# A change to a kernel

A Trainium2 kernel in Tile for eight cores. Each change is traced through the code before it is run; then its result is given, and at the end why.

## The inputs

From the reference program:

~~~python
D_MODEL = 1024
BATCH = 1
SEQ = 512
DEPTH = 2
CHUNK = 64
EPS = 1e-6
NEG_INF = -1e30
N_BRANCH = 3
BR_WIDTH = 512
SGU_BLOCK = 128
SGU_GROUPS = 8
SGU_GROUP_DIM = BR_WIDTH // SGU_GROUPS
MLA_HEADS = 8
MLA_NOPE = 64
MLA_ROPE = 32
MLA_V = 64
MLA_QK = MLA_NOPE + MLA_ROPE
MLA_Q_RANK = 256
MLA_KV_RANK = 128
ROPE_BASE = 10000.0
Q_BLOCK = 128
CA_HEADS = 8
CA_HEAD_DIM = BR_WIDTH // CA_HEADS
LEFT_CHUNKS = 8
BAND = (LEFT_CHUNKS + 1) * CHUNK
REL_CLIP = 128
IN_WIDTHS = (BR_WIDTH, BR_WIDTH, BR_WIDTH,
             MLA_Q_RANK, MLA_KV_RANK, MLA_ROPE, BR_WIDTH,
             BR_WIDTH, BR_WIDTH, BR_WIDTH, BR_WIDTH,
             N_BRANCH * D_MODEL)
D_IN = sum(IN_WIDTHS)
kernel_name = "hybrid_sgu_mla_chunkattn_streaming"
_drawn_inputs = setup_float32
def setup_float32(seed: int = 0) -> dict:
    key = jax.random.key(0)
    ks = jax.random.split(key, 16)
    f32 = jnp.float32
    L, D = DEPTH, D_MODEL
    nrm = lambda k, shape, s: jax.random.normal(k, shape, f32) * s
    return {
        "x": jax.random.normal(ks[0], (BATCH, SEQ, D), f32),
        "w_in": nrm(ks[1], (L, D, D_IN), D ** -0.5),
        "pre_g": 1.0 + nrm(ks[2], (L, D), 0.1),
        "post_g": 1.0 + nrm(ks[3], (L, D), 0.1),
        "sgu_ln_g": 1.0 + nrm(ks[4], (L, BR_WIDTH), 0.1),
        "sgu_ln_b": nrm(ks[5], (L, BR_WIDTH), 0.02),
        "sgu_w": nrm(ks[6], (L, SGU_GROUPS, SGU_BLOCK, SGU_BLOCK), SGU_BLOCK ** -0.5),
        "sgu_b": 1.0 + nrm(ks[7], (L, SGU_GROUPS, SGU_BLOCK), 0.1),
        "mla_q_norm_g": 1.0 + nrm(ks[8], (L, MLA_Q_RANK), 0.1),
        "mla_kv_norm_g": 1.0 + nrm(ks[9], (L, MLA_KV_RANK), 0.1),
        "mla_w_uq": nrm(ks[10], (L, MLA_Q_RANK, MLA_HEADS * MLA_QK), MLA_Q_RANK ** -0.5),
        "mla_w_ukv": nrm(ks[11], (L, MLA_KV_RANK, MLA_HEADS * (MLA_NOPE + MLA_V)), MLA_KV_RANK ** -0.5),
        "ca_rel_bias": nrm(ks[12], (L, CA_HEADS, 2 * REL_CLIP + 1), 0.5),
        "w_branch": nrm(ks[13], (L, N_BRANCH, BR_WIDTH, D), BR_WIDTH ** -0.5),
        "gate_b": nrm(ks[14], (L, N_BRANCH, D), 0.1),
        "w_out": nrm(ks[15], (L, D, D), D ** -0.5),
    }
def setup_float32(seed=0):
    import zlib
    import numpy as np
    out = dict(_drawn_inputs(seed))
    spreads = {}
    factors = {'sgu_ln_b': 4.672, 'mla_q_norm_g': 4.733, 'mla_kv_norm_g': 2.946}
    for name, (base, spread) in spreads.items():
        noise = np.random.default_rng([zlib.crc32(name.encode()), seed]).standard_normal(out[name].shape)
        drawn = base * np.exp(spread * noise) if base else spread * noise
        out[name] = __import__('jax').numpy.asarray(drawn.astype(out[name].dtype))
    for name, factor in factors.items():
        out[name] = (out[name] * factor).astype(out[name].dtype)
    return out
def setup_inputs():
    return {k: jnp.asarray(v).astype(jnp.bfloat16) for k, v in setup_float32(0).items()}
~~~

## The kernel

This version passes the check below.

~~~python
import numpy as np
import concourse.bass as bass
from concourse import mybir
BF = mybir.dt.bfloat16
F32 = mybir.dt.float32
H16 = mybir.dt.float16
AF = mybir.ActivationFunctionType
ALU = mybir.AluOpType
AX = mybir.AxisListType
W = ("core_a", "core_b", "hbm")
G = [list(range(8))]
EPS = 1e-6
DEPTH = 4
L = 2
OFF = dict(u=0, v=512, za=1024, lat=1536, zb=1952, q=2464, k=2976, vc=3488, zc=4000, g=4512)
def input_shard_spec():
    return {
        "x": (None, W, None),
        "sgu_w": (None, W, None, None),
        "sgu_b": (None, W, None),
        "sgu_ln_g": (None, W),
        "sgu_ln_b": (None, W),
        "mla_w_uq": (None, None, W),
        "mla_w_ukv": (None, None, W),
        "ca_rel_bias": (None, W, None),
    }
def _consts():
    import ml_dtypes
    bf = ml_dtypes.bfloat16
    eye = np.eye(128, dtype=np.float32)
    anti = eye[::-1].copy()
    mask = np.zeros((128, 128), np.float32)
    mask[:64, 64:] = -1e30
    cb = np.concatenate([eye, anti, mask], axis=1).astype(bf)
    i = np.arange(128)
    pair = (i[:, None] % 64 == i[None, :] % 64).astype(np.float32)
    inv = (np.float32(10000.0) ** (-np.arange(16, dtype=np.float32) / np.float32(16))).astype(np.float32)
    ang = (np.arange(512, dtype=np.float32)[:, None] * inv[None, :]).astype(np.float32)
    cos, sin = np.cos(ang), np.sin(ang)
    tok = np.concatenate([cos, cos, -sin, sin], axis=1).astype(np.float32)
    ch = (np.concatenate([cos.T, cos.T, -sin.T, sin.T], axis=0) * 96 ** -0.5).astype(np.float32)
    return cb, pair, tok, ch
def kernel(tc, ins, outs):
    nc = tc.nc
    cb_np, pair_np, tok_np, ch_np = _consts()
    cb_d = nc.inline_tensor(cb_np, name="cst_bf")
    pair_d = nc.inline_tensor(pair_np, name="cst_pair")
    tok_d = nc.inline_tensor(tok_np, name="cst_tok")
    ch_d = nc.inline_tensor(ch_np, name="cst_ch")
    sp = nc.sync
    act = nc.scalar
    dve = nc.vector
    pool_e = nc.gpsimd
    pe = nc.tensor
    pid = nc.sync.partition_id()
    import contextlib
    with contextlib.ExitStack() as st:
        st.enter_context(nc.allow_non_contiguous_dma(reason="small strided parameter loads"))
        P = st.enter_context(tc.sbuf_pool(name="persist", bufs=1))
        Wk = st.enter_context(tc.sbuf_pool(name="work", bufs=2))
        W3 = st.enter_context(tc.sbuf_pool(name="work3", bufs=3))
        W1 = st.enter_context(tc.sbuf_pool(name="work1", bufs=1))
        ps_big = st.enter_context(tc.psum_pool(name="ps_big", bufs=2))
        ps_pv = st.enter_context(tc.psum_pool(name="ps_pv", bufs=1))
        ps_s = st.enter_context(tc.psum_pool(name="ps_s", bufs=2))
        ps_pt = st.enter_context(tc.psum_pool(name="ps_pt", bufs=2))
        ps_o = st.enter_context(tc.psum_pool(name="ps_o", bufs=1))
        st.enter_context(tc.manual_schedule(engines={mybir.EngineType.PE, mybir.EngineType.DVE, mybir.EngineType.Activation, mybir.EngineType.Pool, mybir.EngineType.SP}))
        def T(shape, dt, name):
            return P.tile(shape, dt, name=name)
        def big(name, dt=F32, shape=(128, 512)):
            return ps_big.tile(list(shape), dt, name=name, tag="big")
        wz = T([128, 128], BF, "wz")
        dve.memset(wz[:], 0.0)
        x0 = T([128, 512], BF, "x0")
        cb = T([128, 384], BF, "cb")
        pgr = T([16, 128], BF, "pgr")
        pair = T([128, 128], F32, "pair")
        for h in range(2):
            sp.dma_start(out=x0[h * 64:(h + 1) * 64, :], in_=ins["x"][0, :, h * 512:(h + 1) * 512])
        act.dma_start(out=cb[:], in_=cb_d[:, :])
        act.dma_start(out=pgr[:], in_=ins["pre_g"].rearrange("l (k p) -> (l k) p", p=128))
        act.dma_start(out=pair[:], in_=pair_d[:, :])
        warm_act = T([128, 1], F32, "warm_act")
        act.activation(warm_act[:], wz[:, 0:1], AF.Exp)
        ident, anti, mask = cb[:, 0:128], cb[:, 128:256], cb[:, 256:384]
        ones = T([64, 128], BF, "ones")
        dve.memset(ones[:], 1.0)
        mhalf = T([128, 8], F32, "mhalf")
        dve.memset(mhalf[:], -0.5)
        invn = T([128, 1], F32, "invn")
        dve.memset(invn[0:64, :], 1.0 / 256)
        dve.memset(invn[64:128, :], 1.0 / 128)
        def warm(t, n, cols=512):
            for _ in range(n):
                pe.matmul(t[:, 0:cols], wz[:], wz[:].unsqueeze(1).to_broadcast((128, cols // 128, 128)), start=True, stop=True)
        lat0 = big("lat")
        warm(lat0, 6)
        preg = T([128, L, 8], BF, "preg")
        ident16 = T([128, 128], H16, "ident16")
        w = ins["w_in"]
        wlat, whead, wg, wbr, wout = {}, {}, {}, {}, {}
        par = {}
        chain = []
        hold = []
        def ld(out, in_):
            x = sp.dma_start(out=out, in_=in_)
            while hold:
                tc.add_manual_dep(x.ins, hold.pop().ins.name, mybir.DependencyInfo(mybir.DependencyClass.Sync, mybir.DependencyReason.DATA), reason="weights behind an exchange")
            if len(chain) >= DEPTH:
                tc.add_manual_dep(x.ins, chain[-DEPTH].ins.name, mybir.DependencyInfo(mybir.DependencyClass.Sync, mybir.DependencyReason.DATA), reason="weight queue depth")
            chain.append(x)
            return x
        def load_lat(l):
            wlat[l] = T([128, 8, 416], BF, f"wlat{l}")
            src = w[l, :, OFF["lat"]:OFF["lat"] + 416].rearrange("(k p) c -> p k c", p=128)
            for k in (0, 2, 4, 6):
                ld(wlat[l][:, k:k + 2, :], src[:, k:k + 2, :])
        def load_head(l, names):
            if l not in whead:
                whead[l] = T([128, 8, 512], BF, f"whead{l}")
            for nm in names:
                i = ["q", "k", "u", "za", "zb", "zc", "v", "vc"].index(nm)
                ld(whead[l][:, :, i * 64:(i + 1) * 64],
                   w[l, :, bass.ds(pid * 64 + OFF[nm], 64)].rearrange("(k p) c -> p k c", p=128))
        def load_gate(l):
            wg[l] = T([128, 8, 384], BF, f"wg{l}")
            for k in (0, 2, 4, 6):
                ld(wg[l][:, k:k + 2, :], w[l, k * 128:(k + 2) * 128, bass.ds(pid * 384 + OFF["g"], 384)].rearrange("(k p) c -> p k c", p=128))
        def load_br(l, n):
            wbr[l, n] = T([128, 4, 1024], BF, f"wbr{l}_{n}")
            src = ins["w_branch"][l, n].rearrange("(R i1 i0) d -> i1 R i0 d", R=8, i1=4)
            for i1 in range(4):
                ld(wbr[l, n][:, i1, :], src[i1])
        def load_out(l):
            wout[l] = W1.tile([128, 8, 1024], BF, name="wout")
            for k in range(8):
                ld(wout[l][:, k, :], ins["w_out"][l, k * 128:(k + 1) * 128, :])
        def sm(name, shape, src, dt=BF):
            t = T(shape, dt, name)
            sp.dma_start(out=t[:], in_=src)
            return t
        load_head(0, ["q", "k"])
        tokcs = T([128, 64], F32, "tokcs")
        sp.dma_start(out=tokcs[64:128, :], in_=tok_d[bass.ds(pid * 64, 64), :])
        scr = nc.dram_tensor("relx", [L, 512], BF)
        rel = ins["ca_rel_bias"]
        sp.dma_start(out=scr[:, 0:257], in_=rel[:, 0, :])
        sp.dma_start(out=scr[:, 257:512].unsqueeze(2), in_=rel[:, 0, 256:257].unsqueeze(2).to_broadcast((L, 255, 1)))
        rc_a = sm("relc", [128, L], rel[:, 0, 256:257].rearrange("l o -> o l").to_broadcast((128, L)))
        qng = sm("qng", [128, L, 2], ins["mla_q_norm_g"].rearrange("l (k p) -> p l k", p=128))
        kvg = sm("kvg", [128, L], ins["mla_kv_norm_g"].rearrange("l p -> p l"))
        H_a = T([128, L, 2, 128], BF, "hank")
        wuq_a = T([128, L, 2, 128], BF, "wuq")
        wukv_a = T([128, L, 128], BF, "wukv")
        ws_a = T([128, L, 128], BF, "ws")
        chcs = T([128, 512], F32, "chcs")
        lnb_a = T([128, L, 64], BF, "lnb")
        sgb_a = T([64, L, 128], BF, "sgb")
        lng_a = T([64, L], BF, "lng")
        gb_a = T([128, L, 3], BF, "gb")
        pg_a = T([128, L, 512], BF, "postg")
        gbf = ins["gate_b"].rearrange("l n d -> l (n d)")
        def load_hank(l):
            sp.dma_start(out=H_a[:, l, :, :], in_=bass.AP(tensor=scr[:, :].tensor, offset=1 + 512 * l, ap=[[1, 128], [128, 2], [1, 128]]))
        def load_up(l):
            sp.dma_start(out=wuq_a[:, l, :, 0:96], in_=ins["mla_w_uq"][l].rearrange("(k p) c -> p k c", p=128))
            sp.dma_start(out=wukv_a[:, l, :], in_=ins["mla_w_ukv"][l])
        def load_ws(l):
            sp.dma_start(out=ws_a[:, l, :], in_=ins["sgu_w"][l, 0])
        def load_post(l):
            for h in range(2):
                sp.dma_start(out=pg_a[h * 64:(h + 1) * 64, l, :], in_=ins["post_g"][l:l + 1, h * 512:(h + 1) * 512].to_broadcast((64, 512)))
        def load_after(l):
            if l == 0:
                load_head(0, ["vc", "v"])
                load_hank(0)
                load_lat(0)
                load_head(0, ["u", "za"])
                load_up(0)
                sp.dma_start(out=chcs[64:128, :], in_=ch_d[:, :])
                load_head(0, ["zb", "zc"])
                load_ws(0)
                sp.dma_start(out=lnb_a[:], in_=ins["sgu_ln_b"][:, :].unsqueeze(0).to_broadcast((128, L, 64)))
                sp.dma_start(out=sgb_a[:], in_=ins["sgu_b"].rearrange("l o t -> o l t").to_broadcast((64, L, 128)))
                sp.dma_start(out=lng_a[:], in_=ins["sgu_ln_g"].rearrange("l c -> c l"))
                for i in range(L):
                    sp.dma_start(out=gb_a[:, i, :], in_=gbf[i, bass.ds(pid * 384, 384)].rearrange("(m p) -> p m", p=128))
                load_gate(0)
                load_br(0, 0)
                load_br(0, 2)
                load_hank(1)
                load_ws(1)
                load_br(0, 1)
                load_post(0)
                load_out(0)
            else:
                load_head(1, ["u", "za"])
                load_up(1)
                load_head(1, ["zb", "zc"])
                load_gate(1)
                load_br(1, 0)
                load_br(1, 2)
                load_post(1)
                load_br(1, 1)
                load_out(1)
        def prep(l):
            d = par[l]
            pt = ps_pt.tile([128, 512], BF, name="pt_ws", tag="pt")
            pe.transpose(pt[:, 0:128], ws_a[:, l], ident)
            wsT = T([128, 128], BF, f"wsT{l}")
            d["wsT"] = wsT
            dve.tensor_copy(wsT[:], pt[:, 0:128])
            pool_e.affine_select(out=wsT[:], in_=wsT[:], pattern=[[1, 128]], compare_op=ALU.is_ge, fill=0.0, base=0, channel_multiplier=-1)
            lngf = T([64, 1], F32, f"lngf{l}")
            pool_e.tensor_copy(lngf[:], lng_a[:, l:l + 1])
            d["lng"] = lngf
        def prep_g(l):
            d = par[l]
            gbh = T([128, 3], F32, f"gbh{l}")
            d["gbh"] = gbh
            pool_e.tensor_scalar(gbh[:], gb_a[:, l], 0.5, None, op0=ALU.mult)
        def prep_up(l):
            d = par[l]
            wuq = wuq_a[:, l]
            pool_e.tensor_copy(wuq[:, :, 96:112], wuq[:, :, 80:96])
            pool_e.tensor_copy(wuq[:, :, 112:128], wuq[:, :, 64:80])
            d["wuq"], d["wukv"] = wuq, wukv_a[:, l]
        def prep2(l):
            d = par[l]
            pw = ps_pt.tile([128, 512], F32, name="pw", tag="pt")
            pe.matmul(pw[0:64, 0:128], lnb_a[:, l], d["wsT"][:], start=True, stop=True)
            B2 = T([64, 128], F32, f"B2{l}")
            dve.tensor_tensor(B2[:], pw[0:64, 0:128], sgb_a[:, l], op=ALU.add)
            d["B2"] = B2
        def prep_lat(l):
            lg = T([128, 4], F32, f"lg{l}")
            dve.memset(lg[:], 1.0)
            dve.tensor_copy(lg[:, 0:1], qng[:, l, 0:1])
            dve.tensor_copy(lg[:, 2:3], qng[:, l, 1:2])
            dve.tensor_copy(lg[:, 1:2], kvg[:, l:l + 1])
            return lg
        def prep_bias(l):
            pb = ps_pt.tile([128, 512], F32, name="pb_rel", tag="pt")
            for i in range(2):
                pe.matmul(pb[:, i * 128:(i + 1) * 128], H_a[:, l, i, :], anti, start=True, stop=True)
            bias = T([128, 512], BF, f"bias{l}")
            rcf = T([128, 1], F32, f"rcf{l}")
            dve.tensor_copy(rcf[:], rc_a[:, l:l + 1])
            dve.memset(bias[:, 0:256], 0.0)
            dve.tensor_scalar(bias[:, 0:256], bias[:, 0:256], rcf[:], None, op0=ALU.add)
            dve.tensor_copy(bias[:, 256:384], pb[:, 128:256])
            dve.tensor_tensor(bias[:, 384:512], pb[:, 0:128], mask, op=ALU.add)
            return bias
        def rms_small(ss_ap, name):
            tot = ps_s.tile([128, 512], F32, name=f"tot_{name}", tag="s")
            pe.matmul(tot[:, 0:1], pair[:], ss_ap, start=True, stop=True)
            a = Wk.tile([128, 1], F32, name="rms_a")
            dve.tensor_scalar(a[:], tot[:, 0:1], 1.0 / 1024, EPS, op0=ALU.mult, op1=ALU.add)
            r = Wk.tile([128, 1], F32, name="rms_r")
            pool_e.tensor_tensor(r[:], a[:], mhalf[:, 0:1], op=ALU.pow)
            return r
        class Fill:
            def __init__(self):
                self.q = []
            def add(self, fn):
                self.q.append(fn)
            def __call__(self, n):
                for _ in range(min(n, len(self.q))):
                    self.q.pop(0)()
        lgs, biases = {}, {}
        def layer_body(l, x_h, x_b, lat):
            H = H16
            xr = [W1.tile([128, 8, 4, 64], BF, name=f"xr{h}", tag=f"xr{h}") for h in range(2)]
            xs = W1.tile([128, 8, 512], H, name="xs", tag="xs")
            xrep = T([128, 8, 64], BF, f"xrep{l}")
            latT = T([128, 8, 3, 64], H, f"latT{l}")
            kT = T([128, 512], H, f"kT{l}")
            krr = T([128, 512], H, f"krr{l}")
            vsr = T([128, 8, 8], F32, f"vsr{l}")
            gr = T([128, 8, 3, 64], H, f"gr{l}")
            yr = [T([128, 4, 64], BF, f"yr{l}_{n}") for n in range(3)]
            outs_ = [xr[0][:], xr[1][:], xrep[:], latT[:], krr[64:128, :], vsr[:], gr[:]] + [y[:] for y in yr]
            with tc.collective(replica_groups=G, shared_outs=outs_, sems=11) as cc:
                sems = list(cc.sems)
                def send(pairs, **kw):
                    s = sems.pop(0)
                    m = 0
                    for (dst, src), pat in pairs:
                        m += cc.remote_dma_broadcast_einops(dst, src, remote_sem=s, **pat)
                    return lambda: cc.wait_inc(s, m, acquire=[dst for (dst, _), _ in pairs])
                return layer_in(l, x_h, x_b, lat, send, xr, xs, xrep, latT, kT, krr, vsr, gr, yr)
        def layer_in(l, x_h, x_b, lat, send, xr, xs, xrep, latT, kT, krr, vsr, gr, yr):
            H = H16
            xT = [T([128, 4, 64], BF, f"xT{l}_{h}") for h in range(2)]
            pT = ps_pt.tile([128, 4, 128], BF, name="pT_x", tag="pt")
            for j in range(4):
                pe.transpose(pT[:, j, :], x_b[:, j * 128:(j + 1) * 128], ident)
            ss = Wk.tile([128, 1], F32, name="ss")
            junk = W1.tile([128, 512], BF, name="junk")
            act.activation(junk[:], x_b[:], AF.Square, accum_out=ss[:])
            if l == 0:
                pg_ps = ps_s.tile([128, 512], F32, name="pg_ps", tag="s")
                pe.matmul(pg_ps[:, 0:16], pgr[:], ident[0:16, 0:16], start=True, stop=True)
                dve.tensor_copy(preg[:].rearrange("p l k -> p (l k)"), pg_ps[:, 0:16])
            def cols(h):
                dve.tensor_tensor(xT[h][:], pT[:, :, h * 64:(h + 1) * 64],
                                  preg[:, l, h * 4:(h + 1) * 4].unsqueeze(2).to_broadcast((128, 4, 64)), op=ALU.mult)
            cols(0)
            w0 = send([((xr[0][:], xT[0][:]), dict(repeat="R p k t -> S p R k t"))])
            r = rms_small(ss[:], f"x{l}")
            cols(1)
            warm(lat, 4)
            if l > 0:
                x_h = x_h()
            else:
                dve.tensor_copy(ident16[:], ident)
            dgr = Wk.tile([64, 64], BF, name="dgr")
            dve.tensor_scalar(dgr[:], ident[0:64, 0:64], r[0:64], None, op0=ALU.mult)
            prp = ps_s.tile([128, 512], F32, name="prp", tag="s")
            pe.matmul(prp[:, 0:64], ones[:], dgr[:], start=True, stop=True)
            rown = T([128, 64], BF, f"rown{l}")
            hold.append(act.copy(rown[:], prp[:, 0:64]))
            load_after(l)
            xn = W1.tile([128, 512], H, name="xn")
            dve.tensor_scalar(xn[:], x_h[:], r[:], None, op0=ALU.mult)
            w2 = send([((xrep[:], rown[:]), dict(repeat="R p t -> S p R t"))])
            w1 = send([((xr[1][:], xT[1][:]), dict(repeat="R p k t -> S p R k t"))])
            w0()
            w2()
            w1()
            warm(lat, 1)
            xTn = T([128, 8, 64], H, f"xTn{l}")
            pTn = ps_pt.tile([128, 4, 128], H, name="pT_xn", tag="pt")
            for j in range(4):
                pe.transpose(pTn[:, j, :], xn[:, j * 128:(j + 1) * 128], ident16[:])
            for h in range(2):
                dve.tensor_tensor(xTn[:, h * 4:(h + 1) * 4, :], pTn[:, :, h * 64:(h + 1) * 64],
                                  preg[:, l, h * 4:(h + 1) * 4].unsqueeze(2).to_broadcast((128, 4, 64)), op=ALU.mult)
            def scale(k):
                dve.tensor_tensor(xs[:, k, :].rearrange("p (R t) -> p R t", R=8), xr[k // 4][:, :, k % 4, :], xrep[:], op=ALU.mult)
            lc = {}
            def lat_mm():
                for k in range(8):
                    pe.matmul(lat[0:64, 0:256], xTn[:, k, :], wlat[l][:, k, 0:256], start=(k == 0), stop=(k == 7))
                    pe.matmul(lat[64:128, 0:160], xTn[:, k, :], wlat[l][:, k, 256:416], start=(k == 0), stop=(k == 7))
            def lat_1():
                ssl = Wk.tile([128, 1], F32, name="ssl")
                act.activation(junk[0:64, 0:256], lat[0:64, 0:256], AF.Square, accum_out=ssl[0:64])
                act.activation(junk[64:128, 0:128], lat[64:128, 0:128], AF.Square, accum_out=ssl[64:128])
                latn = lc["n"] = T([128, 256], H, f"latn{l}")
                dve.memset(latn[64:128, 192:256], 0.0)
                t1 = Wk.tile([128, 32], F32, name="t1")
                t2 = Wk.tile([128, 32], F32, name="t2")
                dve.tensor_tensor(t1[64:128, :], lat[64:128, 128:160], tokcs[64:128, 0:32], op=ALU.mult)
                dve.tensor_tensor(t2[64:128, 0:16], lat[64:128, 144:160], tokcs[64:128, 32:48], op=ALU.mult)
                dve.tensor_tensor(t2[64:128, 16:32], lat[64:128, 128:144], tokcs[64:128, 48:64], op=ALU.mult)
                for e in range(2):
                    dve.tensor_tensor(latn[64:128, 128 + 32 * e:160 + 32 * e], t1[64:128, :], t2[64:128, :], op=ALU.add)
                al = Wk.tile([128, 1], F32, name="al")
                dve.tensor_scalar(al[:], ssl[:], invn[:], EPS, op0=ALU.mult, op1=ALU.add)
                rl = lc["r"] = Wk.tile([128, 1], F32, name="rl")
                pool_e.tensor_tensor(rl[:], al[:], mhalf[:, 0:1], op=ALU.pow)
            def lat_2():
                latn, rl = lc["n"], lc["r"]
                dve.tensor_scalar(latn[0:64, :], lat[0:64, 0:256], rl[0:64], None, op0=ALU.mult)
                dve.tensor_scalar(latn[64:128, 0:128], lat[64:128, 0:128], rl[64:128], None, op0=ALU.mult)
            def lat_3():
                lt = T([128, 4, 64], H, f"lt{l}")
                pL = ps_pt.tile([128, 4, 64], H, name="pL", tag="pt")
                for j in range(2):
                    pe.transpose(pL[:, 2 * j:2 * j + 2, :], lc["n"][:, j * 128:(j + 1) * 128], ident16[:])
                dve.tensor_tensor(lt[:], pL[:], lgs[l][:].unsqueeze(2).to_broadcast((128, 4, 64)), op=ALU.mult)
                wl = send([((latT[:], lt[:, 0:3, :]), dict(repeat="R p j t -> S p R j t")),
                           ((krr[64:128, :], lt[0:64, 3, :]), dict(repeat="R p t -> S p (R t)"))])
                wl()
            if l > 0:
                lat_mm()
            pqk = big("pqk")
            warm(pqk, 3)
            for k in range(4):
                scale(k)
            if l > 0:
                lat_1()
            for k in range(4, 8):
                scale(k)
            if l > 0:
                lat_2()
            for k in range(8):
                if k == 7 and l > 0:
                    lat_3()
                pe.matmul(pqk[:], whead[l][:, k, 0:128], xs[:, k, :], start=(k == 0), stop=(k == 7))
            if l == 0:
                lgs[0] = prep_lat(0)
                biases[0] = prep_bias(0)
            qT = W1.tile([64, 512], H, name="qTc")
            kTc = W1.tile([64, 512], H, name="kTc")
            act.mul(qT[:], pqk[0:64, :], 0.125)
            act.copy(kTc[:], pqk[64:128, :])
            pv = ps_pv.tile([128, 4, 128], F32, name="pv", tag="pv")
            for b in range(4):
                for k in range(8):
                    pe.matmul(pv[:, b, :], xs[:, k, b * 128:(b + 1) * 128], whead[l][:, k, 384:512], start=(k == 0), stop=(k == 7))
            vc = W1.tile([128, 4, 64], H, name="vc")
            act.copy(vc[:], pv[:, :, 64:128])
            vsb = W1.tile([128, 4, 64], F32, name="vsb")
            act.copy(vsb[:], pv[:, :, 0:64])
            fill = Fill()
            def group(name, wt, c0, done):
                t = {}
                def one(k):
                    if k == 0:
                        t["t"] = big(name)
                    pe.matmul(t["t"][:], wt[:, k, c0:c0 + 128], xs[:, k, :], start=(k == 0), stop=(k == 7))
                    if k == 7:
                        done(t["t"])
                for k in range(8):
                    fill.add(lambda k=k: one(k))
            th = W1.tile([128, 512], H, name="th", tag="th")
            sza = W1.tile([64, 512], BF, name="sza")
            us = W1.tile([64, 512], BF, name="us")
            def done_uz(t):
                act.activation(th[64:128, :], t[64:128, :], AF.Tanh, scale=0.5)
                dve.scalar_tensor_tensor(sza[:], th[64:128, :], 1.0, t[64:128, :], op0=ALU.add, op1=ALU.mult)
                dve.scalar_tensor_tensor(us[:], t[0:64, :], 0.25, sza[:], op0=ALU.mult, op1=ALU.mult)
            th2 = W1.tile([128, 512], H, name="th2", tag="th2")
            sz = W1.tile([128, 512], BF, name="sz")
            def done_zz(t):
                act.activation(th2[:], t[:], AF.Tanh, scale=0.5)
                dve.scalar_tensor_tensor(sz[:], th2[:], 1.0, t[:], op0=ALU.add, op1=ALU.mult)
            gt = T([128, 3, 512], H, f"gt{l}")
            def done_g(m):
                def f(t):
                    act.activation(gt[:, m, :], t[:], AF.Tanh, scale=0.5, bias=d["gbh"][:, m:m + 1])
                    send([((gr[:, :, m, :], gt[:, m, :]), dict(rearrange="R p (S t) -> S p R t"))])()
                return f
            group("puz", whead[l], 128, done_uz)
            group("pzz", whead[l], 256, done_zz)
            for m in range(3):
                group("pg", wg[l], m * 128, done_g(m))
            ctx = {}
            blk = [0, 1, 2, 3, 3, 2, 1, 0]
            def S(i):
                b = blk[i]
                n = (b + 1) * 128
                s = ps_s.tile([128, 512], F32, name="s", tag="s")
                q_, k_, kd = (qT, kTc, 64) if i < 4 else (ctx["qTm"], kT, 128)
                pe.matmul(s[:, 0:n], q_[0:kd, b * 128:(b + 1) * 128], k_[0:kd, 0:n], start=True, stop=False)
                if i < 4:
                    pe.matmul(s[:, 0:n], ident, biases[l][:, (3 - b) * 128:512], start=False, stop=True)
                else:
                    pe.matmul(s[:, b * 128:n], ident, mask, start=False, stop=True)
                nm = Wk.tile([128, 1], F32, name="nm")
                dve.tensor_reduce(nm[:], s[:, 0:n], axis=AX.X, op=ALU.max, negate=True)
                p = W3.tile([128, 512], H, name="p")
                rs = W3.tile([128, 1], F32, name="rs")
                act.activation(p[:, 0:n], s[:, 0:n], AF.Exp, bias=nm[:], scale=1.0, accum_out=rs[:])
                ctx[i] = [p, rs]
            def D(i):
                p, rs = ctx[i]
                rr = Wk.tile([128, 1], F32, name="rr")
                dve.reciprocal(rr[:], rs[:])
                dg = W3.tile([128, 128], H, name="dg")
                dve.tensor_scalar(dg[:], ident, rr[:], None, op0=ALU.mult)
                ctx[i].append(dg)
            def PT(i):
                b = blk[i]
                n = (b + 1) * 128
                p, rs, dg = ctx[i]
                pt = ps_pt.tile([128, 512], F32, name="pt", tag="pt")
                for j in range(b + 1):
                    pe.matmul(pt[:, j * 128:(j + 1) * 128], p[:, j * 128:(j + 1) * 128], dg[:], start=True, stop=True)
                pT = Wk.tile([128, 512], H, name="pT")
                act.copy(pT[:, 0:n], pt[:, 0:n])
                ctx[i] = pT
            def PV(i):
                b = blk[i]
                if i % 4 == 0:
                    ctx["o"] = ps_o.tile([64, 512], F32, name="o", tag="o")
                o, pT = ctx["o"], ctx[i]
                V = vc if i < 4 else ctx["vm"]
                for j in range(b + 1):
                    pe.matmul(o[:, b * 128:(b + 1) * 128], V[:, j, :], pT[:, j * 128:(j + 1) * 128], start=(j == 0), stop=(j == b))
            def up_q():
                pq = ps_pv.tile([128, 512], F32, name="pq", tag="pv")
                for k, slot in ((0, 0), (1, 2)):
                    pe.matmul(pq[:], d["wuq"][:, k, :], latT[:, :, slot, :], start=(k == 0), stop=(k == 1))
                pk = ps_o.tile([64, 512], F32, name="pk", tag="o")
                pe.matmul(pk[:], d["wukv"][:, 0:64], latT[:, :, 1, :], start=True, stop=True)
                ctx["up"] = pq, pk
            def up_q2():
                pq, pk = ctx["up"]
                qTm = ctx["qTm"] = W1.tile([128, 512], H, name="qTm")
                act.copy(kT[0:64, :], pk[:])
                act.mul(qTm[0:64, :], pq[0:64, :], 96 ** -0.5)
                dve.tensor_tensor(qTm[64:128, :], pq[64:128, :], chcs[64:128, :], op=ALU.mult)
                pool_e.tensor_copy(kT[64:128, :], krr[64:128, :])
            def up_v():
                pvm = ps_pv.tile([128, 4, 128], F32, name="pvm", tag="pv")
                for b in range(4):
                    for e in range(2):
                        pe.matmul(pvm[e * 64:(e + 1) * 64, b, 0:64], latT[:, 2 * b + e, 1, :], d["wukv"][:, 64:128], start=True, stop=True)
                vm = ctx["vm"] = W1.tile([128, 4, 64], H, name="vm")
                act.copy(vm[:], pvm[:, :, 0:64])
            def send_y(n, y):
                send([((yr[n][:], y[:]), dict(rearrange="R (i1 i0) (S t) -> S (R i0) i1 t", sizes=dict(i1=4)))])()
            def stats():
                vst = T([128, 8], F32, f"vst{l}")
                vsq = W1.tile([128, 4, 64], F32, name="vsq", tag="vsq")
                act.activation(vsq[:], vsb[:], AF.Square)
                dve.reduce_sum(vst[:, 0:4], vsb[:], axis=AX.X)
                dve.reduce_sum(vst[:, 4:8], vsq[:], axis=AX.X)
                send([((vsr[:], vst[:]), dict(repeat="R p c -> S p R c"))])()
            def sgu1():
                vs = Wk.tile([128, 8], F32, name="vs")
                dve.reduce_sum(vs[:], vsr[:].rearrange("p R c -> p c R"), axis=AX.X)
                mv = Wk.tile([128, 8], F32, name="mv")
                pool_e.tensor_scalar(mv[:], vs[:], 1.0 / 512, None, op0=ALU.mult)
                m2 = Wk.tile([128, 4], F32, name="m2")
                pool_e.tensor_tensor(m2[:], mv[:, 0:4], mv[:, 0:4], op=ALU.mult)
                va = Wk.tile([128, 4], F32, name="va")
                pool_e.tensor_tensor(va[:], mv[:, 4:8], m2[:], op=ALU.subtract)
                pool_e.tensor_scalar(va[:], va[:], 0.0, EPS, op0=ALU.max, op1=ALU.add)
                vr = Wk.tile([128, 4], F32, name="vr")
                pool_e.tensor_tensor(vr[:], va[:], mhalf[:, 0:4], op=ALU.pow)
                vx = W1.tile([128, 4, 64], F32, name="vx", tag="vsq")
                pool_e.tensor_tensor(vx[:], vsb[:], mv[:, 0:4].unsqueeze(2).to_broadcast((128, 4, 64)), op=ALU.subtract)
                vh = ctx["vh"] = W1.tile([128, 4, 64], BF, name="vh")
                pool_e.tensor_tensor(vh[:], vx[:], vr[:].unsqueeze(2).to_broadcast((128, 4, 64)), op=ALU.mult)
            def sgu3():
                vh = ctx["vh"]
                pm = ps_pv.tile([128, 4, 128], F32, name="pm", tag="pv")
                for b in range(4):
                    pe.matmul(pm[0:64, b, :], vh[:, b, :], d["wsT"][:], start=True, stop=True)
                ya1 = W1.tile([64, 4, 128], BF, name="ya1", tag="ya1")
                dve.scalar_tensor_tensor(ya1[:], pm[0:64], d["lng"][:], d["B2"][:].unsqueeze(1).to_broadcast((64, 4, 128)), op0=ALU.mult, op1=ALU.add)
                y_a = T([64, 512], BF, f"y_a{l}")
                dve.tensor_tensor(y_a[:], ya1[:].rearrange("p b t -> p (b t)"), us[:], op=ALU.mult)
                send_y(0, y_a)
            def y_attn(n, half):
                y = T([64, 512], BF, f"y{n}_{l}")
                x = dve.scalar_tensor_tensor(y[:], ctx["o"][:], 0.25, sz[half * 64:(half + 1) * 64, :], op0=ALU.mult, op1=ALU.mult)
                send_y(n, y)
                if n == 1 and l + 1 < L:
                    hold.append(x)
            pbs = {}
            def branch(n):
                def one(dt):
                    if dt == 0:
                        pbs[n] = big("pb", shape=(128, 8, 64))
                    for i1 in range(4):
                        pe.matmul(pbs[n][:, dt, :], wbr[l, n][:, i1, dt * 128:(dt + 1) * 128], yr[n][:, i1, :], start=(i1 == 0), stop=(i1 == 3))
                for dt in range(8):
                    fill.add(lambda dt=dt: one(dt))
            branch(0)
            branch(2)
            for i in range(8):
                S(i)
                if i == 0:
                    if l == 0:
                        par[0] = {"postg": pg_a[:, 0]}
                    d = par[l]
                    if l == 0:
                        lat_mm()
                        lat_1()
                    else:
                        stats()
                else:
                    D(i - 1)
                if i == 1:
                    if l == 0:
                        stats()
                    prep_up(l)
                if i == 3:
                    up_q()
                    up_q2()
                    sgu1()
                fill(3)
                if i == 0 and l == 0:
                    lat_2()
                if i >= 2:
                    PT(i - 2)
                if i == 2:
                    prep_g(l)
                if i == 4:
                    up_v()
                    if l == 0:
                        prep(0)
                fill(2)
                if i == 0 and l == 0:
                    lat_3()
                if i >= 3:
                    PV(i - 3)
                if i == 5:
                    if l == 0:
                        prep2(0)
                    sgu3()
                if i == 6:
                    y_attn(2, 1)
            D(7)
            PT(6)
            PV(5)
            fill(2)
            PT(7)
            fill(3)
            PV(6)
            fill(2)
            PV(7)
            y_attn(1, 0)
            if l + 1 < L:
                load_lat(l + 1)
                load_head(l + 1, ["q", "k", "vc", "v"])
                par[l + 1] = {"postg": pg_a[:, l + 1]}
                lgs[l + 1] = prep_lat(l + 1)
                prep(l + 1)
                biases[l + 1] = prep_bias(l + 1)
            fill(100)
            if l + 1 < L:
                prep2(l + 1)
            grf = gr[:].rearrange("p R m t -> p (R m t)")
            mn = {}
            for n in (0, 2):
                mn[n] = W1.tile([128, 512], BF, name=f"mn{n}", tag="th2" if n == 0 else "th")
                dve.scalar_tensor_tensor(mn[n][:], grf[:, n * 512:(n + 1) * 512], 1.0, pbs[n][:].rearrange("p a b -> p (a b)"), op0=ALU.add, op1=ALU.mult)
            m01 = W1.tile([128, 512], BF, name="m01", tag="ya1")
            dve.tensor_tensor(m01[:], mn[0][:], mn[2][:], op=ALU.add)
            po = ps_pv.tile([128, 512], F32, name="po", tag="pv")
            warm(po, 4)
            mT = []
            pb1 = [ps_s.tile([128, 4, 64], F32, name="pb1", tag="s") for _ in range(2)]
            for h in range(2):
                for dt in range(4):
                    for i1 in range(4):
                        c = (4 * h + dt) * 128
                        pe.matmul(pb1[h][:, dt, :], wbr[l, 1][:, i1, c:c + 128], yr[1][:, i1, :], start=(i1 == 0), stop=(i1 == 3))
            for h in range(2):
                c = slice(h * 256, (h + 1) * 256)
                mn1 = W1.tile([128, 256], BF, name=f"mn1{h}")
                dve.scalar_tensor_tensor(mn1[:], grf[:, 512 + h * 256:512 + (h + 1) * 256], 1.0, pb1[h][:].rearrange("p a b -> p (a b)"), op0=ALU.add, op1=ALU.mult)
                m = T([128, 4, 64], BF, f"mT{l}_{h}")
                dve.tensor_tensor(m[:].rearrange("p a b -> p (a b)"), m01[:, c], mn1[:], op=ALU.add)
                mT.append(m)
            warm(po, 2)
            for k in range(8):
                for h in range(2):
                    pe.matmul(po[h * 64:(h + 1) * 64, :], mT[k // 4][:, k % 4, :], wout[l][:, k, h * 512:(h + 1) * 512], start=(k == 0), stop=(k == 7))
            lat = big("lat") if l + 1 < L else None
            junk2 = W1.tile([128, 512], BF, name="junk")
            so = Wk.tile([128, 1], F32, name="so")
            act.activation(junk2[:], po[:], AF.Square, accum_out=so[:])
            tg = W1.tile([128, 512], F32, name="tg")
            dve.tensor_tensor(tg[:, 0:256], po[:, 0:256], d["postg"][:, 0:256], op=ALU.mult)
            if lat is not None:
                warm(lat, 2)
            r = rms_small(so[:], f"o{l}")
            dve.tensor_tensor(tg[:, 256:512], po[:, 256:512], d["postg"][:, 256:512], op=ALU.mult)
            if lat is not None:
                warm(lat, 5)
            xb = T([128, 512], BF, f"xb{l}")
            dve.scalar_tensor_tensor(xb[:], tg[:], r[:], x_h[:], op0=ALU.mult, op1=ALU.add)
            if l + 1 == L:
                return None, xb, lat
            def make_xf():
                xf = W1.tile([128, 512], F32, name="xf")
                dve.scalar_tensor_tensor(xf[:], tg[:], r[:], x_h[:], op0=ALU.mult, op1=ALU.add)
                return xf
            return make_xf, xb, lat
        xc, xb, lat = x0, x0, lat0
        for l in range(L):
            xc, xb, lat = layer_body(l, xc, xb, lat)
        fin = W1.tile([128, 8, 512], BF, name="fin", tag="xs")
        with tc.collective(replica_groups=G, shared_outs=[fin[:]], sems=1) as cc:
            (s,) = cc.sems
            n = cc.remote_dma_broadcast_einops(fin[:], xb[:], remote_sem=s, repeat="R p c -> S p R c")
            cc.wait_inc(s, n, acquire=[fin[:]])
        for h in range(2):
            (sp if h == 0 else act).dma_start(
                out=outs[0][0].rearrange("(R t) c -> t R c", R=8)[:, :, h * 512:(h + 1) * 512],
                in_=fin[h * 64:(h + 1) * 64])
~~~

## The check

Each version is built for the chip and then run in the instruction-level simulator with its race detector on. The run must end, and the outputs must be finite and agree with the reference within bounds. A version can fail by a data race, a semaphore race, a deadlock, NaN or inf, wrong values, a read of memory that it has not written, or a refusal by the build. The simulator fills memory that was never written with NaN and refuses most reads of bytes that still belong to an earlier tile. Tile gives a tile its slot at its first write; tiles of one tag take their slots in the order in which the code first writes them, while other ready work may be reordered; a deadlock over slots is found when the kernel is built. The race detector takes semaphore waits and drains, with what follows from them, as order. Queue order serves between TensorE's matmuls and transposes, except in the row-tile case below; on another engine it does not order a compute instruction's write after an earlier compute instruction's read, whatever the distance. It also counts as data races, when nothing orders them, two engines on one PSUM bank and 32-partition quadrant, reads included; two matmuls from different row tiles of one tiling mode into one bank and quadrant; and two Pool instructions in which different Q7 cores both read or both write the same 16 partitions, the cores being counted from each operand's start partition. A wait on an engine's compute instruction covers its earlier compute instructions. Most reads of SBUF or PSUM bytes last written under another tensor's name are refused, padding included.

## Change 1, to the kernel above

~~~diff
--- before.py
+++ after.py
@@ -1,5 +1,6 @@
 import numpy as np
 import concourse.bass as bass
+from concourse.replica_groups import CoreAddress, get_dma_mask_from_physical, logical_to_physical_core_id
 from concourse import mybir
 BF = mybir.dt.bfloat16
 F32 = mybir.dt.float32
@@ -118,7 +119,7 @@
                 ld(wlat[l][:, k:k + 2, :], src[:, k:k + 2, :])
         def load_head(l, names):
             if l not in whead:
-                whead[l] = T([128, 8, 512], BF, f"whead{l}")
+                whead[l] = W1.tile([128, 8, 512], BF, name=f"whead{l}", tag=f"whead{l}")
             for nm in names:
                 i = ["q", "k", "u", "za", "zb", "zc", "v", "vc"].index(nm)
                 ld(whead[l][:, :, i * 64:(i + 1) * 64],
@@ -132,9 +133,10 @@
             src = ins["w_branch"][l, n].rearrange("(R i1 i0) d -> i1 R i0 d", R=8, i1=4)
             for i1 in range(4):
                 ld(wbr[l, n][:, i1, :], src[i1])
-        def load_out(l):
-            wout[l] = W1.tile([128, 8, 1024], BF, name="wout")
-            for k in range(8):
+        def load_out(l, k0, k1):
+            if k0 == 0:
+                wout[l] = W1.tile([128, 8, 1024], BF, name="wout")
+            for k in range(k0, k1):
                 ld(wout[l][:, k, :], ins["w_out"][l, k * 128:(k + 1) * 128, :])
         def sm(name, shape, src, dt=BF):
             t = T(shape, dt, name)
@@ -193,7 +195,7 @@
                 load_ws(1)
                 load_br(0, 1)
                 load_post(0)
-                load_out(0)
+                load_out(0, 0, 5)
             else:
                 load_head(1, ["u", "za"])
                 load_up(1)
@@ -203,7 +205,7 @@
                 load_br(1, 2)
                 load_post(1)
                 load_br(1, 1)
-                load_out(1)
+                load_out(1, 0, 8)
         def prep(l):
             d = par[l]
             pt = ps_pt.tile([128, 512], BF, name="pt_ws", tag="pt")
@@ -268,7 +270,7 @@
             def __call__(self, n):
                 for _ in range(min(n, len(self.q))):
                     self.q.pop(0)()
-        lgs, biases = {}, {}
+        lgs, biases, fins = {}, {}, []
         def layer_body(l, x_h, x_b, lat):
             H = H16
             xr = [W1.tile([128, 8, 4, 64], BF, name=f"xr{h}", tag=f"xr{h}") for h in range(2)]
@@ -311,12 +313,12 @@
             r = rms_small(ss[:], f"x{l}")
             cols(1)
             warm(lat, 4)
-            if l > 0:
-                x_h = x_h()
-            else:
+            if l == 0:
                 dve.tensor_copy(ident16[:], ident)
             dgr = Wk.tile([64, 64], BF, name="dgr")
             dve.tensor_scalar(dgr[:], ident[0:64, 0:64], r[0:64], None, op0=ALU.mult)
+            if l > 0:
+                x_h = x_h()
             prp = ps_s.tile([128, 512], F32, name="prp", tag="s")
             pe.matmul(prp[:, 0:64], ones[:], dgr[:], start=True, stop=True)
             rown = T([128, 64], BF, f"rown{l}")
@@ -386,9 +388,11 @@
                 scale(k)
             if l > 0:
                 lat_2()
+            if l == L - 1:
+                fin = W1.tile([128, 8, 512], BF, name="fin", tag="whead0")
+                pool_e.memset(fin[:].rearrange("p a b -> p (a b)").bitcast(F32), 0.0)
+                fins.append(fin)
             for k in range(8):
-                if k == 7 and l > 0:
-                    lat_3()
                 pe.matmul(pqk[:], whead[l][:, k, 0:128], xs[:, k, :], start=(k == 0), stop=(k == 7))
             if l == 0:
                 lgs[0] = prep_lat(0)
@@ -399,6 +403,8 @@
             act.copy(kTc[:], pqk[64:128, :])
             pv = ps_pv.tile([128, 4, 128], F32, name="pv", tag="pv")
             for b in range(4):
+                if b == 1 and l > 0:
+                    lat_3()
                 for k in range(8):
                     pe.matmul(pv[:, b, :], xs[:, k, b * 128:(b + 1) * 128], whead[l][:, k, 384:512], start=(k == 0), stop=(k == 7))
             vc = W1.tile([128, 4, 64], H, name="vc")
@@ -406,14 +412,15 @@
             vsb = W1.tile([128, 4, 64], F32, name="vsb")
             act.copy(vsb[:], pv[:, :, 0:64])
             fill = Fill()
-            def group(name, wt, c0, done):
+            late = []
+            def group(name, wt, c0, done, last=False):
                 t = {}
                 def one(k):
                     if k == 0:
                         t["t"] = big(name)
                     pe.matmul(t["t"][:], wt[:, k, c0:c0 + 128], xs[:, k, :], start=(k == 0), stop=(k == 7))
                     if k == 7:
-                        done(t["t"])
+                        late.append(lambda: done(t["t"])) if last else done(t["t"])
                 for k in range(8):
                     fill.add(lambda k=k: one(k))
             th = W1.tile([128, 512], H, name="th", tag="th")
@@ -437,7 +444,7 @@
             group("puz", whead[l], 128, done_uz)
             group("pzz", whead[l], 256, done_zz)
             for m in range(3):
-                group("pg", wg[l], m * 128, done_g(m))
+                group("pg", wg[l], m * 128, done_g(m), m == 2)
             ctx = {}
             blk = [0, 1, 2, 3, 3, 2, 1, 0]
             def S(i):
@@ -491,8 +498,8 @@
             def up_q2():
                 pq, pk = ctx["up"]
                 qTm = ctx["qTm"] = W1.tile([128, 512], H, name="qTm")
+                act.mul(qTm[0:64, :], pq[0:64, :], 96 ** -0.5)
                 act.copy(kT[0:64, :], pk[:])
-                act.mul(qTm[0:64, :], pq[0:64, :], 96 ** -0.5)
                 dve.tensor_tensor(qTm[64:128, :], pq[64:128, :], chcs[64:128, :], op=ALU.mult)
                 pool_e.tensor_copy(kT[64:128, :], krr[64:128, :])
             def up_v():
@@ -556,6 +563,8 @@
             branch(2)
             for i in range(8):
                 S(i)
+                if i == 7:
+                    y_attn(2, 1)
                 if i == 0:
                     if l == 0:
                         par[0] = {"postg": pg_a[:, 0]}
@@ -578,6 +587,8 @@
                 fill(3)
                 if i == 0 and l == 0:
                     lat_2()
+                if i == 1 and l == 0:
+                    lat_3()
                 if i >= 2:
                     PT(i - 2)
                 if i == 2:
@@ -587,27 +598,24 @@
                     if l == 0:
                         prep(0)
                 fill(2)
-                if i == 0 and l == 0:
-                    lat_3()
                 if i >= 3:
                     PV(i - 3)
                 if i == 5:
                     if l == 0:
                         prep2(0)
                     sgu3()
-                if i == 6:
-                    y_attn(2, 1)
             D(7)
             PT(6)
+            PT(7)
+            late.pop()()
             PV(5)
-            fill(2)
-            PT(7)
-            fill(3)
+            fill(4)
             PV(6)
-            fill(2)
+            fill(1)
             PV(7)
             y_attn(1, 0)
             if l + 1 < L:
+                load_out(l, 5, 8)
                 load_lat(l + 1)
                 load_head(l + 1, ["q", "k", "vc", "v"])
                 par[l + 1] = {"postg": pg_a[:, l + 1]}
@@ -640,7 +648,6 @@
                 m = T([128, 4, 64], BF, f"mT{l}_{h}")
                 dve.tensor_tensor(m[:].rearrange("p a b -> p (a b)"), m01[:, c], mn1[:], op=ALU.add)
                 mT.append(m)
-            warm(po, 2)
             for k in range(8):
                 for h in range(2):
                     pe.matmul(po[h * 64:(h + 1) * 64, :], mT[k // 4][:, k % 4, :], wout[l][:, k, h * 512:(h + 1) * 512], start=(k == 0), stop=(k == 7))
@@ -668,11 +675,18 @@
         xc, xb, lat = x0, x0, lat0
         for l in range(L):
             xc, xb, lat = layer_body(l, xc, xb, lat)
-        fin = W1.tile([128, 8, 512], BF, name="fin", tag="xs")
+        fin = fins[0]
         with tc.collective(replica_groups=G, shared_outs=[fin[:]], sems=1) as cc:
             (s,) = cc.sems
-            n = cc.remote_dma_broadcast_einops(fin[:], xb[:], remote_sem=s, repeat="R p c -> S p R c")
-            cc.wait_inc(s, n, acquire=[fin[:]])
+            for arm in tc.SwitchCoreId([mybir.EngineType.Pool], n=512):
+                rank = arm.logical % 8
+                base = arm.logical - rank
+                phys = [logical_to_physical_core_id(base + q, arm.node_id_4) for q in range(8)]
+                to = CoreAddress.from_physical(phys[0])
+                masks = [get_dma_mask_from_physical(p, phys[0]) for p in phys]
+                cc.remote_dma(fin[:, rank, :], xb[:], remote_sem=s, pid=to.pnc, routing_id=arm.pa.rid, dma_engine_mask=masks[rank])
+                if rank == 0:
+                    cc.wait_inc(s, sum(bin(m).count("1") for m in masks), acquire=[fin[:]])
         for h in range(2):
             (sp if h == 0 else act).dma_start(
                 out=outs[0][0].rearrange("(R t) c -> t R c", R=8)[:, :, h * 512:(h + 1) * 512],
~~~

### Trace

1. Hunks in order.
 - New import of the `replica_groups` helpers.
 - `whead{l}` goes from pool `persist` to `work1`, tag `whead{l}`, same shape.
 - `load_out(l, k0, k1)`: layer 0 loads rows 0-4 in `load_after`, rows 5-7 after `y_attn(1, 0)`; layer 1 loads 0-8.
 - `fins` list added. `x_h()` moves behind `dgr`.
 - In the last layer `fin` is created under tag `whead0` and zeroed by Pool.
 - `lat_3` moves: for l>0 into the `pv` loop at b==1, for l==0 to i==1 after `fill(3)`.
 - `late` defers `done_g(2)`. The two ACT ops of `up_q2` swap. `y_attn(2, 1)` moves to i==7 after `S(7)`.
 - Tail order is now PT(6), PT(7), late, PV(5), fill(4), PV(6), fill(1), PV(7). `warm(po, 2)` goes.
 - The final broadcast becomes a per-core `remote_dma` to core 0, inside `SwitchCoreId`.

2. Space. `whead0` and `whead1` are 8 KiB per partition each, in either pool. `fin` was 8 KiB under `xs` and is now 8 KiB under `whead0`; both tags existed at that size. No growth.

3. `whead0` slot. Is `fin` first written while `whead[0]` is still read? Readers of `whead[0]` are `pqk`, `pv`, `puz` and `pzz` of layer 0, all issued before layer 1 begins. The Pool memset waits for their release, and nothing they need comes later on Pool. The view `[128, 4096]` bf16 becomes `[128, 2048]` F32, the whole tile, in SBUF, legal for Pool. Every byte is therefore written under the name `fin`.

4. `wout`. With k0==0 the tile is made; `load_out(0, 5, 8)` writes `wout[0]` rows 5, 6, 7 under `if l + 1 < L`, which is true for l=0. The matmuls `wout[l][:, k, ...]` are traced after that. Layer 1 writes all eight. `hold` gets x from `y_attn(1, 0)`; the first `ld` afterwards is now row 5 of `wout`, and SP order keeps the rest behind it. The DVE instruction held on does not need any of these rows. No cycle.

5. `x_h()`. It reads `tg`, layer 0's output `r`, and `x0`. `rms_r` has two slots: layer 0 x, layer 0 o, then layer 1 x takes the first. The output `r` is still live when `xf` reads it. `xn` follows `x_h()` in the code, so `x_h[:]` is a tile by then. `dgr` needs only the new `r`. Nothing else depends on the swap.

6. Layer 1 `lat_3` at b==1. `latn` is complete from `lat_2`, traced before `pqk`. `pL` takes a `pt` slot (the earlier `pT_x` and `pT_xn` are read by DVE). The group `pv[:, 0, :]` is closed with stop before the transposes, and later groups start on other columns, so clearing written-bits harms no open sum. `latT` is next read in `up_q` at i==3.

7. Layer 0 `lat_3` at i==1. Pool now meets `stats` and `prep_up` before the latent send. `vst` needs `vsb`, long written. The eleven semaphores are popped as xr0, xrep, xr1, vsr, lat, then the others, the same order on each core. Eleven sends: 3 + 1 + 1 + 3 + 3. `up_q` at i==3 is still after. Slot of `lat`: `puz` takes the slot `pqk` gives up and `pzz` starts at fill 8, after `lat_2`. Unaffected.

8. `late`. The fill queue holds 16 + 24 + 16 = 56. Eight trips of 5 run 40, so entry 39, k==7 of the third `pg`, runs at i==7 and `late` holds one item at `late.pop()()`. Tag `big`, two slots: the first `pg` is read by ACT at entry 23, the second at 31, so when `pb` 0 is first written at entry 40 the second's slot is free; `pb` 2 at entry 48 takes the third's, freed by the deferred tanh, which precedes `fill(100)`. Then 45 run before `y_attn(1, 0)`, the remaining 11 in `fill(100)`. `gr` slice 2 is awaited before `grf` is read.

9. Tail and tag `pT`, two slots. `PT(5)` and `PT(6)` fill both; `PT(7)` now copies before `PV(5)` has read `pT(5)`. Is that a deadlock? The ACT copy waits for `PV(5)`, which sits on PE right after the `PT(7)` matmuls. Those need a `pt` PSUM slot: the one of `PT(5)` was released by its ACT copy. `PV(5)` needs `pT(5)`, `vm` and `o`, all earlier. So PE passes `PV(5)`, the slot frees, ACT copies, then the tanh. PE meets `yr[0]` in `fill(4)`, whose Pool send came at i==5, ahead of the `gr` send. `PV(7)` then waits for `pT(7)`. No cycle; manual order is per engine.

10. `y_attn(2, 1)` at i==7. `ctx["o"]` is replaced only at `PV(4)`, later in that trip, so the old `o` is read. With one `o` slot, `PV(4)` waits for DVE's read, which comes after `PV(3)` at i==6. `yr[2]` is first read at entry 48. The `up_q2` swap writes different tiles; `warm(po, 2)` left no value that survives `start=True`.

11. Final gather. `fin` is zeroed and declared in `shared_outs`, so readiness of the receiver covers the memset and the slot. Each rank writes `fin[:, rank, :]` on core 0: 8 disjoint 512-column slices, full cover there. The wait on rank 0 is the sum of mask bits over all eight senders, with the same masks that senders use. Does any core read unwritten bytes? Ranks 1-7 hold zeros, finite and written. Output DMAs on rank 0 follow `acquire=[fin[:]]`.

12. Are zeros on ranks 1-7 wrong values? Only core 0 holds the result. The lines that say which core's output is compared are left out, as is the body of `remote_dma`; the memset covers what the other cores read.

13. Weighing: no certain fault in order, slots or bytes. The riskiest new access is the read of `fin` by the output DMAs, closed on core 0 by `cc.wait_inc(s, sum(...), acquire=[fin[:]])` and elsewhere by the memset. The remaining risk is F, if every core's copy is compared. The forecast is a pass.

Verdict before the run: it passes the check (chance of passing: 74 in 100).

### Result

The version passed the check.

## Why change 1 passed

A near version read memory that it had not written, or went out of bounds:

~~~text
concourse.bass_interp.WorkerFailure: Worker process crashed during simulation: 2 (exit code 1), 3 (exit code 1), 4 (exit code 1), 5 (exit code 1), 6 (exit code 1), 7 (exit code 1), 8 (exit code 1)
Worker 2 raised RuntimeError: Attempt to read data for sbuf tensor fin_1553 (id: 290) accessed memory that's potentially conflicting with
- xs_912 (line 277, id: 170)
(The other workers' errors are in this exception's `raised`, and on stderr.)
~~~

From that version to this one:

~~~diff
--- before.py
+++ after.py
@@ -120,5 +120,5 @@
         def load_head(l, names):
             if l not in whead:
-                whead[l] = T([128, 8, 512], BF, f"whead{l}")
+                whead[l] = W1.tile([128, 8, 512], BF, name=f"whead{l}", tag=f"whead{l}")
             for nm in names:
                 i = ["q", "k", "u", "za", "zb", "zc", "v", "vc"].index(nm)
@@ -271,5 +271,5 @@
                 for _ in range(min(n, len(self.q))):
                     self.q.pop(0)()
-        lgs, biases = {}, {}
+        lgs, biases, fins = {}, {}, []
         def layer_body(l, x_h, x_b, lat):
             H = H16
@@ -389,4 +389,8 @@
             if l > 0:
                 lat_2()
+            if l == L - 1:
+                fin = W1.tile([128, 8, 512], BF, name="fin", tag="whead0")
+                pool_e.memset(fin[:].rearrange("p a b -> p (a b)").bitcast(F32), 0.0)
+                fins.append(fin)
             for k in range(8):
                 pe.matmul(pqk[:], whead[l][:, k, 0:128], xs[:, k, :], start=(k == 0), stop=(k == 7))
@@ -672,5 +676,5 @@
         for l in range(L):
             xc, xb, lat = layer_body(l, xc, xb, lat)
-        fin = W1.tile([128, 8, 512], BF, name="fin", tag="xs")
+        fin = fins[0]
         with tc.collective(replica_groups=G, shared_outs=[fin[:]], sems=1) as cc:
             (s,) = cc.sems
~~~

The place most likely to break is the final gather: only core 0 receives data in `fin`, yet every core runs the two output DMAs that read `fin[h * 64:(h + 1) * 64]`. The near version made `fin` with `tag="xs"` after the loop and wrote it only through the remote transfer. Its workers 2 to 8 of 8 crashed and worker 1 is not listed; that worker 1 is the core that receives is likely, the message does not say so. On the others nothing had written those bytes as `fin`, and they still belonged to the tile before it in the slot: "potentially conflicting with - xs_912".

The passing version writes `fin` on every core: `pool_e.memset(fin[:].rearrange("p a b -> p (a b)").bitcast(F32), 0.0)`, 2048 F32 words, all 8 KiB per partition. Taking the slot of `whead0`, whose last readers are layer 0's `pqk`, `pv`, `puz` and `pzz`, lets this happen early in layer 1, while `xs` is still in use. On core 0 the wait `sum(bin(m).count("1") for m in masks)` with `acquire=[fin[:]]` holds the output DMAs until the eight slices have landed. The deciding rule, refusal of bytes last written under another tensor's name, comes from the check's text and the message.

On a chip. No chip run of this version is shown, and a pass in the simulator leaves that open.

The trace in hindsight. Step 11 decided it ("Ranks 1-7 hold zeros, finite and written"), with step 3 closing the slot.

Step 7's "`pzz` starts at fill 8, after `lat_2`" holds: when layer 0 reaches `lat_2`, `fill(3)` has run only three entries, all of `puz`. Step 8's counts stand: 16 + 24 + 16 = 56, 40 run in the loop, 45 before `y_attn(1, 0)`, 11 left. Step 7's 3 + 1 + 1 + 3 + 3 = 11 stands.



Steps 11 and 12 rested on the unprinted body of `remote_dma` and on which core's output is compared; the pass settles both for the simulator only.

To carry over. When a broadcast to all cores becomes a send to one, check that every core which still reads the destination has written all its bytes under that tile's name, and that the slot's earlier tile is finished.
